# A change to a kernel

A Trainium2 kernel in raw Bass for eight cores. Each change is traced through the code before it is run; then its result is given, and at the end why.

## The inputs

From the reference program:

~~~python
D_MODEL = 1024
BATCH = 8
SEQ = 2048
DEPTH = 1
CHUNK = 64
SSD_HEADS = 16
SSD_HEAD_DIM = 64
SSD_INNER = SSD_HEADS * SSD_HEAD_DIM
SSD_GROUPS = 2
SSD_STATE = 128
SSD_CONV = 4
SSD_SCAN_CHUNK = CHUNK
CONV_DIM = SSD_INNER + 2 * SSD_GROUPS * SSD_STATE
SB_HEADS = 16
SB_HEAD_DIM = 64
SB_INNER = SB_HEADS * SB_HEAD_DIM
SB_BLOCK = 128
N_BRANCH = 2
IN_SIZES = (SSD_INNER, CONV_DIM, SSD_HEADS, SB_INNER, SB_INNER, SB_INNER, SB_INNER, N_BRANCH * D_MODEL)
IN_COLS = sum(IN_SIZES)
EPS = 1e-6
def setup_inputs(seed: int = 0) -> dict:
    key = jax.random.key(seed)
    ks = jax.random.split(key, 16)
    f32 = jnp.float32
    x = jax.random.normal(ks[0], (BATCH, SEQ, D_MODEL), f32)
    norm_pre = 1.0 + 0.05 * jax.random.normal(ks[1], (DEPTH, D_MODEL), f32)
    w_in = jax.random.normal(ks[2], (DEPTH, D_MODEL, IN_COLS), f32) * D_MODEL ** -0.5
    b_gate = 0.02 * jax.random.normal(ks[3], (DEPTH, N_BRANCH * D_MODEL), f32)
    conv_w = jax.random.normal(ks[4], (DEPTH, SSD_CONV, CONV_DIM), f32) * SSD_CONV ** -0.5
    conv_b = 0.02 * jax.random.normal(ks[5], (DEPTH, CONV_DIM), f32)
    u = jax.random.uniform(ks[6], (DEPTH, SSD_HEADS), f32)
    dt0 = jnp.exp(u * (math.log(0.1) - math.log(0.001)) + math.log(0.001))
    dt_bias = dt0 + jnp.log(-jnp.expm1(-dt0))
    a_log = jnp.log(jax.random.uniform(ks[7], (DEPTH, SSD_HEADS), f32, 1.0, 16.0))
    d_skip = 1.0 + 0.05 * jax.random.normal(ks[8], (DEPTH, SSD_HEADS), f32)
    ssd_norm = 1.0 + 0.05 * jax.random.normal(ks[9], (DEPTH, SSD_INNER), f32)
    w_ssd_proj = jax.random.normal(ks[10], (DEPTH, SSD_INNER, D_MODEL), f32) * SSD_INNER ** -0.5
    w_sb_proj = jax.random.normal(ks[11], (DEPTH, SB_INNER, D_MODEL), f32) * SB_INNER ** -0.5
    w_out = jax.random.normal(ks[12], (DEPTH, D_MODEL, D_MODEL), f32) * D_MODEL ** -0.5
    norm_post = 1.0 + 0.05 * jax.random.normal(ks[13], (DEPTH, D_MODEL), f32)
    return {"x": x, "norm_pre": norm_pre, "w_in": w_in, "b_gate": b_gate,
            "conv_w": conv_w, "conv_b": conv_b, "dt_bias": dt_bias, "a_log": a_log,
            "d_skip": d_skip, "ssd_norm": ssd_norm, "w_ssd_proj": w_ssd_proj,
            "w_sb_proj": w_sb_proj, "w_out": w_out, "norm_post": norm_post}
~~~

## The kernel

This version passes the check below. Parts that the changes do not touch are left out, as marked.

~~~python
import numpy as np
import concourse.bass as bass
import concourse.mybir as mybir
from concourse.bass_utils import run_bass_kernel_spmd
F32 = mybir.dt.float32
BF16 = mybir.dt.bfloat16
AF = mybir.ActivationFunctionType
ALU = mybir.AluOpType
L = 2048
D = 1024
NT = 16
EPS = 1e-6
NDMA = 24
C_ZSSD, C_XBC, C_DT, C_Q, C_K, C_V, C_ZSB, C_G = 0, 1024, 2560, 2576, 3600, 4624, 5648, 6672
class Op:
    __slots__ = ("eng", "idx", "signal", "semval")
    def __init__(self, eng, idx):
        self.eng = eng
# ... lines 19 to 21 left out
class Buf:
    __slots__ = ("wr", "rd", "excl")
    def __init__(self, excl=False):
        self.wr = None
        self.rd = {}
        self.excl = excl
class Sched:
    ENG = ["pe", "act", "dve", "pool", "sp"]
    def __init__(self, nc):
# ... lines 31 to 34 left out
        self.sem = {n: nc.alloc_semaphore("s_" + n) for n in ["pe", "act", "dve", "pool"]}
# ... lines 36 to 40 left out
    def _deps(self, eng, reads, writes, extra=()):
        deps = {}
        def add(o):
# ... lines 44 to 70 left out
    def op(self, eng, fn, r=(), w=()):
        waits = self._deps(eng, r, w)
        o = Op(eng, self.cnt[eng])
        self.cnt[eng] += 1
        self.prog[eng].append(("op", waits, fn, o))
        for b in r:
            b.rd[eng] = o
        for b in w:
            b.wr = o
            b.rd = {}
        return o
    def dma(self, q, out, in_, r=(), w=()):
        half = NDMA // 2
        if q == "pool":
            j = half + self.drr_sw % half
            self.drr_sw += 1
        else:
            j = self.drr % half
            self.drr += 1
        key = "dma%d" % j
        extra = [self.dlast[j]] if self.dlast[j] is not None else []
        waits = self._deps(q, r, w, extra)
        o = Op(key, self.dcnt[j])
        self.dcnt[j] += 1
        o.signal = True
        o.semval = 16 * (o.idx + 1)
        self.dlast[j] = o
        self.prog[q].append(("dma", waits, (out, in_, j), o))
        for b in r:
            b.rd[key] = o
        for b in w:
            b.wr = o
            b.rd = {}
        return o
    def wait_ops(self, eng, ops):
        waits = self._deps(eng, (), (), ops)
        self.prog[eng].append(("wait", waits, None, None))
    def fence(self):
        last = []
        for n in ["pe", "act", "dve", "pool"]:
            for kind, waits, fn, o in reversed(self.prog[n]):
                if kind == "op":
                    last.append(o)
                    break
        last += [o for o in self.dlast if o is not None]
        for n in self.ENG:
            self.wait_ops(n, last)
    def _semh(self, o):
        if o.eng.startswith("dma"):
            return self.dsem[int(o.eng[3:])]
        return self.sem[o.eng]
    def emit(self):
# ... lines 123 to 140 left out
        with nc.Block() as block:
            @block.tensor
            def _(e):
                run("pe", e)
            @block.scalar
            def _(e):
                run("act", e)
            @block.vector
            def _(e):
                run("dve", e)
            @block.gpsimd
            def _(e):
                run("pool", e)
            @block.sync
            def _(e):
                run("sp", e)
def make_consts():
    a = np.arange(128)
    ident = (a[:, None] == a[None, :]).astype(np.float32)
# ... lines 160 to 166 left out
NCONST = 7
(CI_ID, CI_LE, CI_GT, CI_ONES, CI_NEGGE, CI_NEGONES, CI_MASKM) = range(7)
def build(dbg=None, upto="all"):
    nc = bass.Bass("TRN2", target_bir_lowering=False)
    dbg = dbg or []
    def din(name, shape):
        return nc.dram_tensor(name, list(shape), F32, kind="ExternalInput").ap()
    x_d = din("x", [L, D])
# ... lines 175 to 178 left out
    cst_d = din("cst", [128, NCONST * 128])
    npre_d = din("npre_pc", [128, 8])
    npost_d = din("npost_bc", [128, D])
    ssdn_d = din("ssdn_bc", [128, D])
    bgate_d = din("bgate_pc", [128, 16])
    convw_d = din("convw_pc", [128, 48])
    convb_d = din("convb_pc", [128, 12])
    hv_d = din("headvec_bc", [128, 48])
    y_d = nc.dram_tensor("y", [L, D], F32, kind="ExternalOutput").ap()
    dbg_d = {}
    for name, shape in dbg:
        dbg_d[name] = nc.dram_tensor("dbg_" + name, list(shape), F32, kind="ExternalOutput").ap()
    K = Sched(nc)
    def sb(name, shape, dt=F32):
        return nc.alloc_sbuf_tensor(name, list(shape), dt)
    cf = sb("cf", [128, NCONST * 128], F32)
    cb = sb("cb", [128, NCONST * 128], BF16)
    B_cf, B_cb = Buf(), Buf()
    def CF(i):
        return cf[:, i * 128:(i + 1) * 128]
# ... lines 199 to 211 stand in the diff
    ps = [psall[:, i, :] for i in range(8)]
# ... lines 213 to 227 stand in the diff
    wrr = [0]
    w_in_v = w_in.rearrange("(c p) e -> p c e", p=128)
    def load_w(segs, src=None):
        i = wrr[0] % 2
        wrr[0] += 1
        srcv = w_in_v if src is None else src
        off = 0
        ops = []
        for si, (c0, n) in enumerate(segs):
            if si == 0:
                o = K.dma("pool", wst[i][:, :, off:off + n], srcv[:, :, c0:c0 + n], w=B_wst[i])
            else:
                o = K.dma("pool", wst[i][:, :, off:off + n], srcv[:, :, c0:c0 + n])
            ops.append(o)
            off += n
        for s in range(4):
# ... lines 244 to 300 stand in the diff
        nc.sbuf_base, nc.sbuf_top = m
    def finish(dumps):
        for it in dumps:
            if it is None:
                continue
            name, ap, bufs = it
            out_ops.append(K.dma("sp", dbg_d[name], ap, r=bufs))
        K.wait_ops("sp", out_ops)
        K.emit()
        return nc
    def dump_bf(name, src_ap, shape, bufs):
        dst = dbg_d[name]
        if len(shape) == 3:
# ... lines 314 to 323 stand in the diff
        for c in range(8):
            K.op("pe", lambda e, c=c: e.matmul(ps[bank][:], lhsT=wt[:, c, coff:coff + 128],
                                                rhs=hT[:, c, g * 512:(g + 1) * 512], start=(c == 0), stop=(c == 7)),
                 r=list(bw) + hT_bufs(g), w=[B_ps[bank]])
    def proj_tok(wt, bw, coff, ncols, t, out_ap, bank):
        for c in range(8):
# ... lines 330 to 335 stand in the diff
    Btok = sb("Btok", [128, NT, 256], BF16)
    B_Btok = [Buf() for _ in range(NT)]
    BT = sb("BT", [128, 2, L], BF16)
# ... lines 339 to 488 stand in the diff
    B_xw = [Buf(), Buf()]
    msc = sb("msc", [128, 256])
    B_msc = Buf()
    seg = [sb("seg%d" % i, [128, 16, 128]) for i in range(2)]
    B_seg = [[Buf(), Buf()] for _ in range(2)]
    def load_seg(c):
        K.dma("sp", seg[c % 2][:].rearrange("p h l -> p (h l)"),
              cs_dr[c * 16:(c + 1) * 16, :].rearrange("h l -> (h l)").unsqueeze(0).to_broadcast([128, 2048]),
              r=[B_csd], w=B_seg[c % 2])
    load_seg(0)
    attnT = sb("attnT", [128, 16, 128], BF16)
    B_attn = [Buf() for _ in range(16)]
# ... lines 501 to 505 left out
    B_gn = [Buf(), Buf()]
# ... lines 507 to 509 left out
    B_prevbf = [Buf(), Buf()]
    sst = sb("sst", [128, 8])
    B_sst = [Buf(), Buf()]
    B_sst2 = Buf()
    def front(c):
        tok = slice(c * 128, (c + 1) * 128)
        xw_, bxw = xw[c % 2], B_xw[c % 2]
# ... lines 517 to 522 stand in the diff
            r=bsg + [B_cs], w=bsg)
        K.op("dve", lambda e: e.tensor_scalar(out=sg[:], in0=sg[:], scalar1=60.0, scalar2=None, op0=ALU.min), r=bsg, w=bsg)
        yield
        for g in range(2):
            K.op("act", lambda e, g=g: e.activation(out=sg[:, g * 8:(g + 1) * 8, :], in_=sg[:, g * 8:(g + 1) * 8, :], func=AF.Exp),
                 r=[bsg[g]], w=[bsg[g]])
        for g in range(2):
            K.op("pe", lambda e, g=g: e.matmul(ps[2][:, g * 128:(g + 1) * 128], lhsT=BT[:, g, tok], rhs=CT[:, g, tok],
                                               start=True, stop=True),
                 r=[B_BT[g], B_CT[g]], w=[B_ps[2]])
        K.op("dve", lambda e: e.tensor_tensor(out=msc[:].rearrange("p (g l) -> p g l", g=2),
                                              in0=ps[2][:, 0:256].rearrange("p (g l) -> p g l", g=2),
                                              in1=CF(CI_LE).unsqueeze(1).to_broadcast([128, 2, 128]), op=ALU.mult),
             r=[B_ps[2], B_cf], w=[B_msc])
        yield
        K.op("dve", lambda e: e.tensor_tensor(
            out=xw_[:].rearrange("p (h d) -> p h d", h=16), in0=xs_tok[:, c, :].rearrange("p (h d) -> p h d", h=16),
            in1=dts[:, 6, c, :].unsqueeze(2).to_broadcast([128, 16, 64]), op=ALU.mult),
            r=[B_xs[c], B_dts], w=[bxw])
        yield
# ... lines 543 to 549 stand in the diff
                out=attnT[:, g * 8:(g + 1) * 8, :], in0=sg[:, g * 8:(g + 1) * 8, :],
                in1=msc[:, g * 128:(g + 1) * 128].unsqueeze(1).to_broadcast([128, 8, 128]), op=ALU.mult),
                r=[bsg[g], B_msc], w=B_attn[g * 8:(g + 1) * 8])
            yield
            for h in range(g * 8, g * 8 + 8):
                K.op("pe", lambda e, h=h, g=g: e.matmul(
                    ps[5 + g][:, (h % 8) * 64:(h % 8 + 1) * 64], lhsT=attnT[:, h, :], rhs=xs_tok[:, c, h * 64:(h + 1) * 64],
                    start=True, stop=True), r=[B_attn[h], B_xs[c]], w=[B_ps[5 + g]])
            yield
        for g in range(2):
            K.op("dve", lambda e, g=g: e.tensor_tensor(out=yA_[:, g * 512:(g + 1) * 512], in0=ps[5 + g][:],
                                                       in1=yA_[:, g * 512:(g + 1) * 512], op=ALU.add),
                 r=[B_ps[5 + g], byA[g]], w=[byA[g]])
            yield
    def back(c):
        tok = slice(c * 128, (c + 1) * 128)
        s_, bs_ = sz[c % 2], B_sz[c % 2]
        xw_, bxw = xw[c % 2], B_xw[c % 2]
        yA_, byA = yA[c % 2], B_yA[c % 2]
        if c > 0:
            for g in range(2):
# ... lines 571 to 573 left out
                K.op("dve", lambda e, g=g: e.tensor_tensor(
# ... lines 575 to 577 left out
                    r=[B_ps[7], B_exa], w=[B_yB[g]])
                yield
        if c < NT - 1:
            for g in range(2):
                bank = 1 if g == 0 else 7
                K.op("pe", lambda e, g=g, bank=bank: e.matmul(
                    ps[bank][:], lhsT=Btok[:, c, g * 128:(g + 1) * 128], rhs=xw_[:, g * 512:(g + 1) * 512], start=True, stop=True),
                    r=[B_Btok[c], bxw], w=[B_ps[bank]])
                pv = prev[:, g * 512:(g + 1) * 512]
                if c == 0:
                    K.op("dve", lambda e, pv=pv, bank=bank: e.tensor_copy(out=pv, in_=ps[bank][:]), r=[B_ps[bank]], w=[B_prev[g]])
                else:
                    K.op("dve", lambda e, pv=pv, g=g: e.tensor_tensor(
                        out=pv.rearrange("p (h d) -> p h d", h=8), in0=pv.rearrange("p (h d) -> p h d", h=8),
                        in1=exa[:, c, 32 + g * 8:32 + (g + 1) * 8].unsqueeze(2).to_broadcast([128, 8, 64]), op=ALU.mult),
                        r=[B_prev[g], B_exa], w=[B_prev[g]])
                    K.op("dve", lambda e, pv=pv, bank=bank: e.tensor_tensor(out=pv, in0=ps[bank][:], in1=pv, op=ALU.add),
                         r=[B_ps[bank], B_prev[g]], w=[B_prev[g]])
# ... lines 596 to 606 stand in the diff
                K.op("dve", lambda e, hs=hs: e.tensor_tensor(out=yA_[:, hs], in0=yA_[:, hs], in1=yB[:, hs], op=ALU.add),
                     r=[byA[g], B_yB[g]], w=[byA[g]])
                yield
        for g in range(2):
            hs = slice(g * 512, (g + 1) * 512)
            K.op("dve", lambda e, hs=hs: e.tensor_tensor(out=yA_[:, hs], in0=yA_[:, hs], in1=s_[:, hs], op=ALU.mult),
                 r=[byA[g], bs_[g]], w=[byA[g]])
            yield
        for g in range(2):
            K.op("act", lambda e, g=g: e.activation(out=yB[:, g * 512:(g + 1) * 512], in_=yA_[:, g * 512:(g + 1) * 512],
                                                    func=AF.Square, accum_out=sst[:, g:g + 1]),
                 r=[byA[g]], w=[B_yB[g], B_sst[g]])
        K.op("act", lambda e: e.activation(out=sst[:, 2:4], in_=sst[:, 0:2], func=AF.Ln, bias=EPS, scale=1.0 / 512),
             r=B_sst, w=[B_sst2])
        K.op("act", lambda e: e.activation(out=sst[:, 4:6], in_=sst[:, 2:4], func=AF.Exp, scale=-0.5), r=[B_sst2], w=[B_sst2])
        yield
        for g in range(2):
# ... lines 624 to 630 stand in the diff
                                                  identity=CB(CI_ID)), r=[B_gn[i // 4], B_cb], w=[B_ps[0]])
        K.op("act", lambda e: e.activation(out=xs_tok[:, c, :], in_=psbf(0), func=AF.Copy), r=[B_ps[0]], w=[B_xs[c]])
        yield
    def interleave(gens, weights):
        active = [[g, w] for g, w in zip(gens, weights)]
        while active:
            for it in list(active):
                for _ in range(it[1]):
# ... lines 639 to 644 left out
    for c in range(NT):
# ... lines 646 to 683 left out
    def inproj_qk(hp, wt, bw):
        par, j = hp % 2, hp % 2
        for g in range(4):
            for kind in range(2):
                proj_feat(wt, bw, kind * 256 + j * 128, g, 7)
                dst, bd = ((kT, B_k), (qT, B_q))[1 - kind]
# ... lines 690 to 697 left out
    def inproj_all():
        for qt in range(4):
            if qt == 0:
                wt, bw = pre_w["ip0a"]
                wt2, bw2 = pre_w["ip0b"]
            else:
                wt, bw = load_w([(C_Q + qt * 256, 256), (C_K + qt * 256, 256)])
# ... lines 705 to 713 left out
    def bg_step(cur):
        k_ = len(done)
# ... lines 716 to 726 left out
    for hp in range(8):
        for Qs in ((3, 0), (2, 1)):
            blocks = []
            fs = 0
            for u, Q in enumerate(Qs):
                nblk = 4 * Q + 4
                for idx in range(nblk):
                    c = nblk - 1 - idx
                    i = c - 4 * Q
                    T = dict(hp=hp, Q=Q, u=u, idx=idx, c=c, i=i, q0=max(i, 0) * 128, fs=None)
# ... lines 737 to 745 left out
    def prep(T):
        hp, q0, c, Q, idx = T["hp"], T["q0"], T["c"], T["Q"], T["idx"]
        par = hp % 2
        b0 = 2 * (T["n"] % 3)
# ... lines 750 to 752 left out
        for a_ in range(2):
# ... lines 754 to 795 left out
    def act(T):
        q0 = T["q0"]
        b0 = 2 * (T["n"] % 3)
        if T["ph"] == 0:
            dst, bd = slot_ap(T)
            fn = AF.Softplus
        else:
            dst, bd = wtb[T["n"] % 3][:, :, q0:512], B_wt[T["n"] % 3]
# ... lines 804 to 813 left out
        for a_ in range(2):
# ... lines 815 to 853 left out
    for hf in range(2):
# ... lines 855 to 859 left out
    for i2 in range(2):
        wt, bw = pre_w["zsb%d" % i2]
        for j in range(4):
            hp = i2 * 4 + j
            for g in range(4):
                k_ = (j * 4 + g) % 2
                bank = 4 * k_
# ... lines 867 to 874 left out
    B_gs = [Buf(), Buf()]
    tt = [sb("tt%d" % i, [128, 512]) for i in range(2)]
    B_tt = [Buf(), Buf()]
    for d in range(8):
        wt, bw = load_w([(C_G + d * 128, 128), (C_G + 1024 + d * 128, 128)])
        if d == 5:
            K.dma("pool", wA[:, :, 0:512], wout_v[:, :, 0:512], w=[B_wA[0]])
        for g in range(4):
            st = (d * 4 + g) % 2
            ba, bb_, bg1, bg2 = 4 * st, 4 * st + 1, 4 * st + 2, 4 * st + 3
            yb = B_xs[4 * g:4 * g + 4]
# ... lines 886 to 889 left out
            ogb = [B_og[hp][a][g] for hp in range(8) for a in range(2)]
            for c in range(8):
                K.op("pe", lambda e, c=c, bb_=bb_, d=d, g=g: e.matmul(
                    ps[bb_][:], lhsT=wB[:, c, d * 128:(d + 1) * 128], rhs=ogT[:, c, g * 512:(g + 1) * 512],
                    start=(c == 0), stop=(c == 7)), r=[B_wB[d // 4]] + ogb, w=[B_ps[bb_]])
            proj_feat(wt, bw, 0, g, bg1)
            proj_feat(wt, bw, 128, g, bg2)
# ... lines 897 to 903 stand in the diff
                                                            op=ALU.add), r=[B_tt[0], B_tt[1]], w=B_mg[4 * g:4 * g + 4])
# ... lines 905 to 910 stand in the diff
    B_fin = [Buf()]
    junk2 = sb("junk2", [128, 512], BF16)
    B_junk2 = Buf()
    st2 = sb("st2", [128, 4 * NT])
    B_st2 = [Buf() for _ in range(NT)]
    for t0_ in range(2):
        K.dma("sp", xb2[t0_][:], x_d[t0_ * 128:(t0_ + 1) * 128, :], w=[B_xb2[t0_]])
    def fin_mm(t):
        b0 = 2 * (t % 3)
        for hf in range(2):
            for c in range(8):
                K.op("pe", lambda e, c=c, hf=hf, bank=b0 + hf: e.matmul(
                    ps[bank][:], lhsT=mergedT[:, c, t * 128:(t + 1) * 128], rhs=wA[:, c, hf * 512:(hf + 1) * 512],
                    start=(c == 0), stop=(c == 7)), r=[B_wA[hf], B_mg[t]], w=[B_ps[b0 + hf]])
    def fin_stats(t):
        b0 = 2 * (t % 3)
        for hf in range(2):
            K.op("act", lambda e, hf=hf, bank=b0 + hf: e.activation(out=junk2[:], in_=ps[bank][:],
                                                                    func=AF.Square, accum_out=st2[:, 4 * t + hf:4 * t + hf + 1]),
                 r=[B_ps[b0 + hf]], w=[B_junk2, B_st2[t]])
        K.op("dve", lambda e: e.tensor_tensor(out=st2[:, 4 * t + 2:4 * t + 3], in0=st2[:, 4 * t:4 * t + 1],
                                              in1=st2[:, 4 * t + 1:4 * t + 2], op=ALU.add), r=[B_st2[t]], w=[B_st2[t]])
        K.op("act", lambda e: e.activation(out=st2[:, 4 * t + 3:4 * t + 4], in_=st2[:, 4 * t + 2:4 * t + 3], func=AF.Ln,
                                           bias=EPS, scale=1.0 / D), r=[B_st2[t]], w=[B_st2[t]])
        K.op("act", lambda e: e.activation(out=st2[:, 4 * t + 2:4 * t + 3], in_=st2[:, 4 * t + 3:4 * t + 4], func=AF.Exp,
                                           scale=-0.5), r=[B_st2[t]], w=[B_st2[t]])
    def fin_apply(t):
        xt, bx = xb2[t % 3], B_xb2[t % 3]
        if t + 2 < NT:
            K.dma("sp", xb2[(t + 2) % 3][:], x_d[(t + 2) * 128:(t + 3) * 128, :], w=[B_xb2[(t + 2) % 3]])
        f_, bf_ = fin[0], B_fin[0]
        b0 = 2 * (t % 3)
        for hf in range(2):
# ... lines 944 to 950 stand in the diff
    fin_mm(1)
    fin_stats(0)
    for t in range(NT):
        if t + 2 < NT:
            fin_mm(t + 2)
        if t + 1 < NT:
            fin_stats(t + 1)
        fin_apply(t)
    K.wait_ops("sp", out_ops)
# ... lines 960 to 991 left out
~~~

## The check

Each version is built for the chip and then run in the instruction-level simulator with its race detector on. The run must end, and the outputs must be finite and agree with the reference within bounds. A version can fail by a data race, a semaphore race, a deadlock, NaN or inf, wrong values, a read of memory that it has not written, or a refusal by the build. The simulator fills memory that was never written with NaN and refuses most reads of bytes that still belong to an earlier tile.

## Change 1, to the kernel above

~~~diff
--- before.py
+++ after.py
@@ -199,13 +199,11 @@
     def CB(i):
         return cb[:, i * 128:(i + 1) * 128]
     npre = sb("npre", [128, 8])
-    npost = sb("npost", [128, D])
-    ssdn = sb("ssdn", [128, D])
     bgate = sb("bgate", [128, 16])
     convw = sb("convw", [128, 48])
     convb = sb("convb", [128, 12])
     hv = sb("hv", [128, 48])
-    B_par = Buf()
+    B_npre, B_bgate, B_convw, B_convb, B_hv, B_npost, B_ssdn = [Buf() for _ in range(7)]
     hT = sb("hT", [128, 8, L], BF16)
     B_hT = [Buf() for _ in range(NT)]
     psall = nc.alloc_psum_tensor("ps", [128, 8, 512], F32)
@@ -213,15 +211,6 @@
     B_ps = [Buf(excl=True) for _ in range(8)]
     def psbf(i):
         return ps[i].bitcast(BF16)
-    def load_consts():
-        K.dma("pool", cb[:], cst_d, w=[B_cb])
-        K.dma("sp", cf[:], cst_d, w=[B_cf])
-        ops_ = []
-        for t_, d_ in [(npre, npre_d), (npost, npost_d), (ssdn, ssdn_d), (bgate, bgate_d),
-                       (convw, convw_d), (convb, convb_d), (hv, hv_d)]:
-            ops_.append(K.dma("sp", t_[:], d_))
-        B_par.wr = ops_[-1]
-        return ops_
     out_ops = []
     wst = [sb("wst%d" % i, [128, 8, 512], BF16) for i in range(2)]
     B_wst = [[Buf() for _ in range(4)] for _ in range(2)]
@@ -244,57 +233,6 @@
             B_wst[i][s].wr = ops[s] if s < len(ops) else ops[0]
         return wst[i], B_wst[i]
     pre_w = {}
-    mA = (nc.sbuf_base, nc.sbuf_top)
-    xbuf = [sb("xbuf%d" % i, [128, D]) for i in range(4)]
-    B_xbuf = [Buf(), Buf(), Buf(), Buf()]
-    hb = [sb("hb%d" % i, [128, D], BF16) for i in range(2)]
-    B_hb = [Buf(), Buf()]
-    junk = sb("junk", [128, D], BF16)
-    B_junk = Buf()
-    stat = sb("stat", [128, 3 * NT])
-    B_stat = [Buf() for _ in range(NT)]
-    def a_stats(t):
-        xt, bx = xbuf[t % 4], B_xbuf[t % 4]
-        K.dma("sp", xt[:], x_d[t * 128:(t + 1) * 128, :], w=[bx])
-        ss = stat[:, 3 * t:3 * t + 1]
-        rms = stat[:, 3 * t + 1:3 * t + 2]
-        rstd = stat[:, 3 * t + 2:3 * t + 3]
-        K.op("dve", lambda e: e.scalar_tensor_tensor(out=junk[:], in0=xt[:], scalar=1.0, in1=xt[:], op0=ALU.mult, op1=ALU.mult,
-                                                     accum_out=ss), r=[bx], w=[B_junk, B_stat[t]])
-        K.op("act", lambda e: e.activation(out=rms, in_=ss, func=AF.Sqrt, bias=EPS, scale=1.0 / D),
-             r=[B_stat[t]], w=[B_stat[t]])
-        K.op("dve", lambda e: e.reciprocal(out=rstd, in_=rms), r=[B_stat[t]], w=[B_stat[t]])
-    def a_apply(t):
-        xt, bx = xbuf[t % 4], B_xbuf[t % 4]
-        rstd = stat[:, 3 * t + 2:3 * t + 3]
-        h_, bh = hb[t % 2], B_hb[t % 2]
-        K.op("act", lambda e: e.activation(out=h_[:], in_=xt[:], func=AF.Copy, scale=rstd), r=[bx, B_stat[t]], w=[bh])
-        pi = t % 2
-        for c in range(8):
-            K.op("pe", lambda e, c=c: e.transpose(out=psbf(pi)[:, c * 128:(c + 1) * 128],
-                                                  in_=h_[:, c * 128:(c + 1) * 128], identity=CB(CI_ID)),
-                 r=[bh, B_cb], w=[B_ps[pi]])
-    def a_evac(t):
-        pi = t % 2
-        K.op("dve", lambda e: e.tensor_tensor(
-            out=hT[:, :, t * 128:(t + 1) * 128],
-            in0=psbf(pi).rearrange("p (c l) -> p c l", c=8),
-            in1=npre[:, :].unsqueeze(2).to_broadcast([128, 8, 128]), op=ALU.mult),
-            r=[B_ps[pi], B_par], w=[B_hT[t]])
-    a_stats(0)
-    a_stats(1)
-    par_ops = load_consts()
-    pre_w["c1"] = load_w([(C_XBC, 512)])
-    K.wait_ops("dve", par_ops)
-    K.wait_ops("act", par_ops)
-    K.wait_ops("pe", par_ops)
-    for t in range(-1, NT):
-        if 0 <= t + 2 < NT:
-            a_stats(t + 2)
-        if 0 <= t + 1 < NT:
-            a_apply(t + 1)
-        if t >= 0:
-            a_evac(t)
     def mark():
         return (nc.sbuf_base, nc.sbuf_top)
     def release(m):
@@ -314,10 +252,6 @@
             dst = dst.rearrange("p (a b) -> p a b", a=shape[1])
         out_ops.append(K.dma("pool", dst, src_ap, r=bufs))
         return None
-    if upto == "A":
-        return finish([dump_bf("hT", hT[:], [128, 8, L], B_hT)])
-    K.fence()
-    release(mA)
     def hT_bufs(g):
         return B_hT[4 * g:4 * g + 4]
     def proj_feat(wt, bw, coff, g, bank):
@@ -330,6 +264,13 @@
             K.op("pe", lambda e, c=c: e.matmul(out_ap, lhsT=hT[:, c, t * 128:(t + 1) * 128],
                                                 rhs=wt[:, c, coff:coff + ncols], start=(c == 0), stop=(c == 7)),
                  r=list(bw) + [B_hT[t]], w=[B_ps[bank]])
+    def copy_op(eng, out_ap, in_ap, r, w):
+        if eng == "act":
+            K.op("act", lambda e: e.activation(out=out_ap, in_=in_ap, func=AF.Copy), r=r, w=w)
+        else:
+            K.op(eng, lambda e: e.tensor_copy(out=out_ap, in_=in_ap), r=r, w=w)
+    mhalf = sb("mhalf", [128, 2])
+    B_mhalf = Buf()
     xs_tok = sb("xs_tok", [128, NT, 1024], BF16)
     B_xs = [Buf() for _ in range(NT)]
     mC = mark()
@@ -339,150 +280,260 @@
     B_BT = [Buf(), Buf()]
     CT = sb("CT", [128, 2, L], BF16)
     B_CT = [Buf(), Buf()]
+    region = sb("region", [128, 4 * D])
+    dts = region[:, 0:1792].rearrange("p (k t h) -> p k t h", k=7, t=NT)
+    B_dts = Buf()
+    exa = region[:, 1792:2560].rearrange("p (t k) -> p t k", t=NT)
+    B_exa = Buf()
+    csT = region[:, 2560:2816].rearrange("p (k l) -> p k l", k=2)
+    B_csT = Buf()
+    aneg = region[:, 2816:2832]
+    B_aneg = Buf()
+    B_cs = Buf()
+    cs_dr = nc.dram_tensor("cs_rows", [256, 128], F32).ap()
+    B_csd = Buf()
+    sz_dr = nc.dram_tensor("sz_rows", [L, 1024], BF16).ap()
+    B_szd = [Buf() for _ in range(NT)]
+    mC1 = mark()
+    xbuf = [region[:, i * D:(i + 1) * D] for i in range(4)]
+    B_xbuf = [Buf(), Buf(), Buf(), Buf()]
+    hb = [sb("hb%d" % i, [128, D], BF16) for i in range(2)]
+    B_hb = [Buf(), Buf()]
+    junk = sb("junk", [128, D], BF16)
+    B_junk = Buf()
+    stat = sb("stat", [128, 2 * NT])
+    B_stat = [Buf() for _ in range(NT)]
     wz = sb("wz", [128, 8, 1040], BF16)
     B_wz = [Buf(), Buf(), Buf()]
-    K.dma("pool", wz[:, :, 1024:1040], w_in_v[:, :, C_DT:C_DT + 16], w=[B_wz[2]])
-    K.dma("pool", wz[:, :, 0:512], w_in_v[:, :, 0:512], w=[B_wz[0]])
-    K.dma("pool", wz[:, :, 512:1024], w_in_v[:, :, 512:1024], w=[B_wz[1]])
-    mC1 = mark()
     xraw = [sb("xraw%d" % i, [128, 3 + L]) for i in range(3)]
     B_xraw = [[Buf() for _ in range(5)] for _ in range(3)]
     acc = [sb("acc%d" % i, [128, L]) for i in range(2)]
     B_acc = [Buf(), Buf()]
     xcT = [sb("xcT%d" % i, [128, L], BF16) for i in range(2)]
     B_xcT = [Buf(), Buf()]
-    for i in range(3):
-        K.op("pool", lambda e, i=i: e.memset(xraw[i][:, 0:3], 0.0), w=[B_xraw[i][4]])
-    evq = [0]
-    def evac_eng():
-        evq[0] += 1
-        return "act" if evq[0] % 2 == 0 else "dve"
-    def copy_op(eng, out_ap, in_ap, r, w):
-        if eng == "act":
-            K.op("act", lambda e: e.activation(out=out_ap, in_=in_ap, func=AF.Copy), r=r, w=w)
-        else:
-            K.op(eng, lambda e: e.tensor_copy(out=out_ap, in_=in_ap), r=r, w=w)
-    c1w = {}
-    def projC(cbk):
-        if cbk == 0:
-            c1w["wt"], c1w["bw"] = pre_w["c1"]
-        elif cbk % 4 == 0:
-            c1w["wt"], c1w["bw"] = load_w([(C_XBC + (cbk // 4) * 512, 512)])
-        wt, bw = c1w["wt"], c1w["bw"]
-        j = cbk % 4
+    zst = [sb("zst%d" % i, [128, 1024], BF16) for i in range(2)]
+    B_zst = [[Buf(), Buf()] for _ in range(2)]
+    def a_load(t):
+        K.dma("sp", xbuf[t % 4], x_d[t * 128:(t + 1) * 128, :], w=[B_xbuf[t % 4]])
+    def a_stats(t):
+        xt, bx = xbuf[t % 4], B_xbuf[t % 4]
+        ss = stat[:, 2 * t:2 * t + 1]
+        rstd = stat[:, 2 * t + 1:2 * t + 2]
+        K.op("act", lambda e: e.activation(out=junk[:], in_=xt, func=AF.Square, scale=1.0 / 32.0, accum_out=ss),
+             r=[bx], w=[B_junk, B_stat[t]])
+        K.op("pool", lambda e: e.tensor_scalar(out=ss, in0=ss, scalar1=EPS, scalar2=None, op0=ALU.add),
+             r=[B_stat[t]], w=[B_stat[t]])
+        K.op("pool", lambda e: e.tensor_tensor(out=rstd, in0=ss, in1=mhalf[:, 0:1], op=ALU.pow),
+             r=[B_stat[t], B_mhalf], w=[B_stat[t]])
+    def a_apply(t):
+        xt, bx = xbuf[t % 4], B_xbuf[t % 4]
+        rstd = stat[:, 2 * t + 1:2 * t + 2]
+        h_, bh = hb[t % 2], B_hb[t % 2]
+        K.op("act", lambda e: e.activation(out=h_[:], in_=xt, func=AF.Copy, scale=rstd), r=[bx, B_stat[t]], w=[bh])
+        pi = t % 2
+        for c in range(8):
+            K.op("pe", lambda e, c=c: e.transpose(out=psbf(pi)[:, c * 128:(c + 1) * 128],
+                                                  in_=h_[:, c * 128:(c + 1) * 128], identity=CB(CI_ID)),
+                 r=[bh, B_cb], w=[B_ps[pi]])
+    def a_evac(t):
+        pi = t % 2
+        K.op("dve", lambda e: e.tensor_tensor(
+            out=hT[:, :, t * 128:(t + 1) * 128],
+            in0=psbf(pi).rearrange("p (c l) -> p c l", c=8),
+            in1=npre[:, :].unsqueeze(2).to_broadcast([128, 8, 128]), op=ALU.mult),
+            r=[B_ps[pi], B_npre], w=[B_hT[t]])
+    xw_blk = {}
+    def proj_g(cbk, g, eng):
+        wt, bw = xw_blk[cbk // 4]
         xi = cbk % 3
-        xr = xraw[xi]
-        for g in range(4):
-            bank = 2 + (cbk * 4 + g) % 4
-            proj_feat(wt, bw, j * 128, g, bank)
-            copy_op("act", xr[:, 3 + g * 512:3 + (g + 1) * 512], ps[bank][:], [B_ps[bank]], [B_xraw[xi][g]])
-    def convC(cbk):
-        xi = cbk % 3
-        ai = cbk % 2
-        xr = xraw[xi]
-        a_ = acc[ai]
+        bank = 2 + (cbk * 4 + g) % 4
+        proj_feat(wt, bw, (cbk % 4) * 128, g, bank)
+        copy_op(eng, xraw[xi][:, 3 + g * 512:3 + (g + 1) * 512], ps[bank][:], [B_ps[bank]], [B_xraw[xi][g]])
+    def z_unit(u):
+        t, hf = u // 2, u % 2
+        bank = 6 + hf
+        proj_tok(wz, [B_wz[hf]], hf * 512, 512, t, ps[bank][:], bank)
+        zs, bz = zst[t % 2], B_zst[t % 2]
+        K.op("act", lambda e: e.activation(out=zs[:, hf * 512:(hf + 1) * 512], in_=ps[bank][:], func=AF.Silu),
+             r=[B_ps[bank]], w=[bz[hf]])
+        if hf == 1:
+            K.dma("sp", sz_dr[t * 128:(t + 1) * 128, :], zs[:], r=bz, w=[B_szd[t]])
+    def ident(cbk):
+        xr, a_ = xraw[cbk % 3], acc[cbk % 2]
         K.op("act", lambda e: e.activation(
             out=a_[:], in_=xr[:, 3:3 + L], func=AF.Identity,
             scale=convw[:, cbk * 4 + 3:cbk * 4 + 4], bias=convb[:, cbk:cbk + 1]),
-            r=B_xraw[xi] + [B_par], w=[B_acc[ai]])
+            r=B_xraw[cbk % 3] + [B_convw, B_convb], w=[B_acc[cbk % 2]])
+    def taps(cbk):
+        xr, a_ = xraw[cbk % 3], acc[cbk % 2]
         for tap in (2, 1, 0):
             K.op("dve", lambda e, tap=tap: e.scalar_tensor_tensor(
                 out=a_[:], in0=xr[:, tap:tap + L], scalar=convw[:, cbk * 4 + tap:cbk * 4 + tap + 1],
                 in1=a_[:], op0=ALU.mult, op1=ALU.add),
-                r=B_xraw[xi] + [B_par, B_acc[ai]], w=[B_acc[ai]])
-        if cbk + 2 < 12:
-            projC(cbk + 2)
+                r=B_xraw[cbk % 3] + [B_convw, B_acc[cbk % 2]], w=[B_acc[cbk % 2]])
+    def conv_dst(cbk):
         if cbk < 8:
-            dst, bd = xcT[ai][:], B_xcT[ai]
-        elif cbk < 10:
-            dst, bd = BT[:, cbk - 8, :], B_BT[cbk - 8]
-        else:
-            dst, bd = CT[:, cbk - 10, :], B_CT[cbk - 10]
-        K.op("act", lambda e: e.activation(out=dst, in_=a_[:], func=AF.Silu), r=[B_acc[ai]], w=[bd])
+            return xcT[cbk % 2][:], B_xcT[cbk % 2]
         if cbk < 10:
-            for half in range(2):
-                pi = half
-                for i in range(8):
-                    t = half * 8 + i
-                    K.op("pe", lambda e, pi=pi, i=i, t=t: e.transpose(
-                        out=psbf(pi)[:, i * 128:(i + 1) * 128], in_=dst[:, t * 128:(t + 1) * 128],
-                        identity=CB(CI_ID)), r=[bd, B_cb], w=[B_ps[pi]])
-                if cbk < 8:
-                    oap = xs_tok[:, half * 8:(half + 1) * 8, cbk * 128:(cbk + 1) * 128]
-                    wb_ = B_xs[half * 8:(half + 1) * 8]
-                else:
-                    oap = Btok[:, half * 8:(half + 1) * 8, (cbk - 8) * 128:(cbk - 7) * 128]
-                    wb_ = B_Btok[half * 8:(half + 1) * 8]
-                copy_op("dve" if half == 0 else "act", oap, psbf(pi).rearrange("p (t l) -> p t l", t=8), [B_ps[pi]], wb_)
-    projC(0)
-    projC(1)
-    for cbk in range(12):
-        convC(cbk)
+            return BT[:, cbk - 8, :], B_BT[cbk - 8]
+        return CT[:, cbk - 10, :], B_CT[cbk - 10]
+    def silu(cbk):
+        dst, bd = conv_dst(cbk)
+        K.op("act", lambda e: e.activation(out=dst, in_=acc[cbk % 2][:], func=AF.Silu), r=[B_acc[cbk % 2]], w=[bd])
+    def trans(cbk):
+        if cbk >= 10:
+            return
+        src, bs = conv_dst(cbk)
+        for half in range(2):
+            for i in range(8):
+                t = half * 8 + i
+                K.op("pe", lambda e, half=half, i=i, t=t: e.transpose(
+                    out=psbf(half)[:, i * 128:(i + 1) * 128], in_=src[:, t * 128:(t + 1) * 128],
+                    identity=CB(CI_ID)), r=[bs, B_cb], w=[B_ps[half]])
+    def trans_evac(cbk):
+        if cbk >= 10:
+            return
+        for half in range(2):
+            ts_ = slice(half * 8, (half + 1) * 8)
+            if cbk < 8:
+                oap, wb_ = xs_tok[:, ts_, cbk * 128:(cbk + 1) * 128], B_xs[ts_]
+            else:
+                oap, wb_ = Btok[:, ts_, (cbk - 8) * 128:(cbk - 7) * 128], B_Btok[ts_]
+            copy_op("dve", oap, psbf(half).rearrange("p (t l) -> p t l", t=8), [B_ps[half]], wb_)
+    def dt_proj():
+        for t in range(NT):
+            proj_tok(wz, [B_wz[2]], 1024, 16, t, ps[6][:, t * 16:(t + 1) * 16], 6)
+        K.op("dve", lambda e: e.tensor_tensor(out=dts[:, 0, :, :], in0=ps[6][:, 0:NT * 16].rearrange("p (t h) -> p t h", t=NT),
+                                              in1=hv[:, 0:16].unsqueeze(1).to_broadcast([128, NT, 16]), op=ALU.add),
+             r=[B_ps[6], B_hv], w=[B_dts] + B_xbuf)
+        K.op("dve", lambda e: e.tensor_scalar(out=dts[:, 2, :, :], in0=dts[:, 0, :, :], scalar1=-1.0, scalar2=None, op0=ALU.mult),
+             r=[B_dts], w=[B_dts])
+        K.op("dve", lambda e: e.tensor_tensor(out=dts[:, 1, :, :], in0=dts[:, 0, :, :], in1=dts[:, 2, :, :], op=ALU.min),
+             r=[B_dts], w=[B_dts])
+    def dt_soft():
+        K.op("act", lambda e: e.activation(out=aneg, in_=hv[:, 16:32], func=AF.Exp), r=[B_hv], w=[B_aneg] + B_xbuf)
+        K.op("act", lambda e: e.activation(out=dts[:, 2, :, :], in_=dts[:, 1, :, :], func=AF.Exp, scale=1.0),
+             r=[B_dts], w=[B_dts])
+        K.op("act", lambda e: e.activation(out=dts[:, 3, :, :], in_=dts[:, 2, :, :], func=AF.Ln, bias=1.0, scale=1.0),
+             r=[B_dts], w=[B_dts])
+        K.op("dve", lambda e: e.tensor_scalar(out=aneg, in0=aneg, scalar1=-1.0, scalar2=None, op0=ALU.mult),
+             r=[B_aneg], w=[B_aneg])
+        K.op("dve", lambda e: e.scalar_tensor_tensor(out=dts[:, 4, :, :].rearrange("p t h -> p (t h)"),
+                                                     in0=dts[:, 0, :, :].rearrange("p t h -> p (t h)"), scalar=0.0,
+                                                     in1=dts[:, 3, :, :].rearrange("p t h -> p (t h)"),
+                                                     op0=ALU.max, op1=ALU.add), r=[B_dts], w=[B_dts])
+        K.op("dve", lambda e: e.tensor_tensor(out=dts[:, 5, :, :], in0=dts[:, 4, :, :],
+                                              in1=aneg.unsqueeze(1).to_broadcast([128, NT, 16]), op=ALU.mult),
+             r=[B_dts, B_aneg], w=[B_dts])
+        K.op("dve", lambda e: e.tensor_scalar(out=dts[:, 2, :, :], in0=dts[:, 4, :, :], scalar1=1e-18, scalar2=None, op0=ALU.max),
+             r=[B_dts], w=[B_dts])
+    def dt_cum():
+        for t in range(NT):
+            bank = 6 + t // 8
+            for k_, ci in enumerate((CI_LE, CI_GT, CI_ONES)):
+                col = (t % 8) * 48 + k_ * 16
+                K.op("pe", lambda e, bank=bank, col=col, ci=ci, t=t: e.matmul(
+                    ps[bank][:, col:col + 16], lhsT=CF(ci), rhs=dts[:, 5, t, :], start=True, stop=True),
+                    r=[B_cf, B_dts], w=[B_ps[bank]])
+        K.op("act", lambda e: e.activation(out=dts[:, 1, :, :], in_=dts[:, 2, :, :], func=AF.Ln), r=[B_dts], w=[B_cs, B_dts])
+        for hb_ in range(2):
+            K.op("act", lambda e, hb_=hb_: e.activation(
+                out=exa[:, hb_ * 8:(hb_ + 1) * 8, :].rearrange("p t k -> p (t k)"), in_=ps[6 + hb_][:, 0:384], func=AF.Exp),
+                r=[B_ps[6 + hb_]], w=[B_exa] + B_xbuf)
+        for hb_ in range(2):
+            K.op("dve", lambda e, hb_=hb_: e.tensor_copy(
+                out=dts[:, 0, hb_ * 8:(hb_ + 1) * 8, :],
+                in_=ps[6 + hb_][:, 0:384].rearrange("p (t k) -> p t k", t=8)[:, :, 0:16]), r=[B_ps[6 + hb_]], w=[B_cs, B_dts])
+    def dt_rows():
+        K.op("dve", lambda e: e.tensor_tensor(out=dts[:, 2, :, :], in0=dts[:, 0, :, :], in1=dts[:, 1, :, :], op=ALU.subtract),
+             r=[B_cs, B_dts], w=[B_cs, B_dts])
+        K.op("dve", lambda e: e.tensor_tensor(out=dts[:, 6, :, :], in0=dts[:, 4, :, :], in1=exa[:, :, 16:32], op=ALU.mult),
+             r=[B_dts, B_exa], w=[B_dts])
+        for k_ in range(2):
+            K.op("pe", lambda e, k_=k_: e.transpose(
+                out=ps[6][:, k_ * 128:(k_ + 1) * 128], in_=dts[:, 0, k_ * 8:(k_ + 1) * 8, :].rearrange("p t h -> p (t h)"),
+                identity=CF(CI_ID)), r=[B_cs, B_cf], w=[B_ps[6]])
+        K.op("dve", lambda e: e.tensor_copy(out=csT, in_=ps[6][:, 0:256].rearrange("p (k l) -> p k l", k=2)),
+             r=[B_ps[6]], w=[B_csT] + B_xbuf)
+        K.dma("sp", cs_dr.rearrange("(k p) l -> p k l", k=2), csT, r=[B_csT], w=[B_csd])
+    K.op("pool", lambda e: e.memset(mhalf[:], -0.5), w=[B_mhalf])
+    a_load(0)
+    K.dma("pool", cb[:], cst_d, w=[B_cb])
+    K.dma("sp", npre[:], npre_d, w=[B_npre])
+    a_load(1)
+    a_load(2)
+    a_load(3)
+    K.dma("sp", convw[:], convw_d, w=[B_convw])
+    K.dma("sp", convb[:], convb_d, w=[B_convb])
+    xw_blk[0] = load_w([(C_XBC, 512)])
+    for i in range(3):
+        K.op("pool", lambda e, i=i: e.memset(xraw[i][:, 0:3], 0.0), w=[B_xraw[i][4]])
+    a_stats(0)
+    a_stats(1)
+    for t in range(-1, NT):
+        if 0 <= t + 2 < NT and t >= 0:
+            a_stats(t + 2)
+        if 0 <= t + 1 < NT:
+            a_apply(t + 1)
+            if t + 5 < NT:
+                a_load(t + 5)
+        if t >= 0:
+            a_evac(t)
+        if t == 6:
+            xw_blk[1] = load_w([(C_XBC + 512, 512)])
+        if t == 11:
+            K.dma("pool", wz[:, :, 1024:1040], w_in_v[:, :, C_DT:C_DT + 16], r=[B_hT[10]], w=[B_wz[2]])
+            for hf in range(2):
+                K.dma("pool", wz[:, :, hf * 512:(hf + 1) * 512], w_in_v[:, :, hf * 512:(hf + 1) * 512], w=[B_wz[hf]])
+        if t >= 4 and t % 4 < 3:
+            proj_g(t % 4, t // 4 - 1, "dve" if t % 4 == 1 else "act")
+    K.dma("sp", hv[:], hv_d, w=[B_hv])
+    K.dma("sp", cf[:], cst_d, w=[B_cf])
+    K.dma("sp", bgate[:], bgate_d, w=[B_bgate])
+    for cbk in range(3):
+        proj_g(cbk, 3, "act")
+    if upto == "A":
+        return finish([dump_bf("hT", hT[:], [128, 8, L], B_hT)])
+    zq = list(range(32))
+    def z_units(n):
+        for _ in range(n):
+            if zq:
+                z_unit(zq.pop(0))
+    ident(0)
+    for i in range(12):
+        taps(i)
+        if i + 1 < 12:
+            ident(i + 1)
+        nb = i + 2
+        if 3 <= nb < 12:
+            proj_g(nb, 0, "act")
+            proj_g(nb, 1, "act")
+            if nb == 4:
+                xw_blk[2] = load_w([(C_XBC + 1024, 512)])
+        if i >= 1:
+            trans(i - 1)
+            trans_evac(i - 1)
+        if 3 <= nb < 12:
+            z_units(1)
+            proj_g(nb, 2, "act")
+            proj_g(nb, 3, "act")
+            z_units(1)
+        if i == 1:
+            dt_proj()
+        elif i == 2:
+            dt_soft()
+        elif i == 3:
+            dt_cum()
+        elif i == 4:
+            dt_rows()
+        if i == 0 or i >= 10:
+            z_units(4 if i == 0 else 5)
+        silu(i)
+    trans(11)
     K.fence()
     release(mC1)
-    dts = sb("dts", [128, 7, NT, 16])
-    B_dts = Buf()
-    exa = sb("exa", [128, NT, 48])
-    B_exa = Buf()
-    aneg = sb("aneg", [128, 16])
-    B_aneg = Buf()
-    K.op("act", lambda e: e.activation(out=aneg[:], in_=hv[:, 16:32], func=AF.Exp), r=[B_par], w=[B_aneg])
-    K.op("dve", lambda e: e.tensor_scalar(out=aneg[:], in0=aneg[:], scalar1=-1.0, scalar2=None, op0=ALU.mult),
-         r=[B_aneg], w=[B_aneg])
-    for t in range(NT):
-        proj_tok(wz, [B_wz[2]], 1024, 16, t, ps[2][:, t * 16:(t + 1) * 16], 2)
-    K.op("dve", lambda e: e.tensor_tensor(out=dts[:, 0, :, :], in0=ps[2][:, 0:NT * 16].rearrange("p (t h) -> p t h", t=NT),
-                                          in1=hv[:, 0:16].unsqueeze(1).to_broadcast([128, NT, 16]), op=ALU.add),
-         r=[B_ps[2], B_par], w=[B_dts])
-    K.op("dve", lambda e: e.tensor_scalar(out=dts[:, 2, :, :], in0=dts[:, 0, :, :], scalar1=-1.0, scalar2=None, op0=ALU.mult),
-         r=[B_dts], w=[B_dts])
-    K.op("dve", lambda e: e.tensor_tensor(out=dts[:, 1, :, :], in0=dts[:, 0, :, :], in1=dts[:, 2, :, :], op=ALU.min),
-         r=[B_dts], w=[B_dts])
-    K.op("act", lambda e: e.activation(out=dts[:, 2, :, :], in_=dts[:, 1, :, :], func=AF.Exp, scale=1.0),
-         r=[B_dts], w=[B_dts])
-    K.op("act", lambda e: e.activation(out=dts[:, 3, :, :], in_=dts[:, 2, :, :], func=AF.Ln, bias=1.0, scale=1.0),
-         r=[B_dts], w=[B_dts])
-    K.op("dve", lambda e: e.scalar_tensor_tensor(out=dts[:, 4, :, :].rearrange("p t h -> p (t h)"),
-                                                 in0=dts[:, 0, :, :].rearrange("p t h -> p (t h)"), scalar=0.0,
-                                                 in1=dts[:, 3, :, :].rearrange("p t h -> p (t h)"),
-                                                 op0=ALU.max, op1=ALU.add), r=[B_dts], w=[B_dts])
-    K.op("dve", lambda e: e.tensor_tensor(out=dts[:, 5, :, :], in0=dts[:, 4, :, :],
-                                          in1=aneg[:, :].unsqueeze(1).to_broadcast([128, NT, 16]), op=ALU.mult),
-         r=[B_dts, B_aneg], w=[B_dts])
-    for t in range(NT):
-        bank = 3 + t // 8
-        for k_, ci in enumerate((CI_LE, CI_GT, CI_ONES)):
-            col = (t % 8) * 48 + k_ * 16
-            K.op("pe", lambda e, bank=bank, col=col, ci=ci, t=t: e.matmul(
-                ps[bank][:, col:col + 16], lhsT=CF(ci), rhs=dts[:, 5, t, :], start=True, stop=True),
-                r=[B_cf, B_dts], w=[B_ps[bank]])
-    for hb_ in range(2):
-        K.op("act", lambda e, hb_=hb_: e.activation(
-            out=exa[:, hb_ * 8:(hb_ + 1) * 8, :].rearrange("p t k -> p (t k)"), in_=ps[3 + hb_][:, 0:384], func=AF.Exp),
-            r=[B_ps[3 + hb_]], w=[B_exa])
-    K.op("dve", lambda e: e.tensor_tensor(out=dts[:, 6, :, :], in0=dts[:, 4, :, :], in1=exa[:, :, 16:32], op=ALU.mult),
-         r=[B_dts, B_exa], w=[B_dts])
-    B_cs = Buf()
-    for hb_ in range(2):
-        K.op("dve", lambda e, hb_=hb_: e.tensor_copy(
-            out=dts[:, 0, hb_ * 8:(hb_ + 1) * 8, :],
-            in_=ps[3 + hb_][:, 0:384].rearrange("p (t k) -> p t k", t=8)[:, :, 0:16]), r=[B_ps[3 + hb_], B_dts], w=[B_cs])
-    csT = sb("csT", [128, 2, 128])
-    B_csT = Buf()
-    for k_ in range(2):
-        K.op("pe", lambda e, k_=k_: e.transpose(
-            out=ps[5][:, k_ * 128:(k_ + 1) * 128], in_=dts[:, 0, k_ * 8:(k_ + 1) * 8, :].rearrange("p t h -> p (t h)"),
-            identity=CF(CI_ID)), r=[B_cs, B_cf], w=[B_ps[5]])
-    K.op("dve", lambda e: e.tensor_copy(out=csT[:], in_=ps[5][:, 0:256].rearrange("p (k l) -> p k l", k=2)),
-         r=[B_ps[5]], w=[B_csT])
-    cs_dr = nc.dram_tensor("cs_rows", [256, 128], F32).ap()
-    B_csd = Buf()
-    K.dma("sp", cs_dr.rearrange("(k p) l -> p k l", k=2), csT[:], r=[B_csT], w=[B_csd])
-    K.op("dve", lambda e: e.tensor_scalar(out=dts[:, 2, :, :], in0=dts[:, 4, :, :], scalar1=1e-18, scalar2=None, op0=ALU.max),
-         r=[B_dts], w=[B_cs])
-    K.op("act", lambda e: e.activation(out=dts[:, 1, :, :], in_=dts[:, 2, :, :], func=AF.Ln), r=[B_cs], w=[B_cs])
-    K.op("dve", lambda e: e.tensor_tensor(out=dts[:, 2, :, :], in0=dts[:, 0, :, :], in1=dts[:, 1, :, :], op=ALU.subtract),
-         r=[B_cs], w=[B_cs])
+    ssdn = sb("ssdn", [128, D])
+    K.dma("sp", ssdn[:], ssdn_d, w=[B_ssdn])
     sz = [sb("sz%d" % i, [128, 1024], BF16) for i in range(2)]
     B_sz = [[Buf(), Buf()], [Buf(), Buf()]]
     xw = [sb("xw%d" % i, [128, 1024], BF16) for i in range(2)]
@@ -517,6 +568,7 @@
         yA_, byA = yA[c % 2], B_yA[c % 2]
         if c + 1 < NT:
             load_seg(c + 1)
+        K.dma("sp", sz[c % 2][:], sz_dr[c * 128:(c + 1) * 128, :], r=[B_szd[c]], w=B_sz[c % 2])
         sg, bsg = seg[c % 2], B_seg[c % 2]
         K.op("dve", lambda e: e.tensor_tensor(
             out=sg[:], in0=sg[:], in1=dts[:, 2, c, :].unsqueeze(2).to_broadcast([128, 16, 128]), op=ALU.subtract),
@@ -543,7 +595,7 @@
         K.op("dve", lambda e: e.tensor_tensor(
             out=yA_[:].rearrange("p (h d) -> p h d", h=16), in0=xs_tok[:, c, :].rearrange("p (h d) -> p h d", h=16),
             in1=hv[:, 32:48].unsqueeze(2).to_broadcast([128, 16, 64]), op=ALU.mult),
-            r=[B_xs[c], B_par], w=byA)
+            r=[B_xs[c], B_hv], w=byA)
         yield
         for g in range(2):
             K.op("dve", lambda e, g=g: e.tensor_tensor(
@@ -596,11 +648,6 @@
                 K.op("act", lambda e, pv=pv, g=g: e.activation(out=prevbf[:, g * 512:(g + 1) * 512], in_=pv, func=AF.Copy),
                      r=[B_prev[g]], w=[B_prevbf[g]])
                 yield
-        for hf in range(2):
-            proj_tok(wz, [B_wz[hf]], hf * 512, 512, c, ps[hf][:], hf)
-            K.op("act", lambda e, hf=hf: e.activation(out=s_[:, hf * 512:(hf + 1) * 512], in_=ps[hf][:], func=AF.Silu),
-                 r=[B_ps[hf]], w=[bs_[hf]])
-        yield
         if c > 0:
             for g in range(2):
                 hs = slice(g * 512, (g + 1) * 512)
@@ -624,7 +671,7 @@
             K.op("dve", lambda e, g=g: e.scalar_tensor_tensor(
                 out=gn[:, g * 512:(g + 1) * 512], in0=yA_[:, g * 512:(g + 1) * 512], scalar=sst[:, 4 + g:5 + g],
                 in1=ssdn[:, g * 512:(g + 1) * 512], op0=ALU.mult, op1=ALU.mult),
-                r=[byA[g], B_sst2, B_par], w=[B_gn[g]])
+                r=[byA[g], B_sst2, B_ssdn], w=[B_gn[g]])
             yield
         for i in range(8):
             K.op("pe", lambda e, i=i: e.transpose(out=psbf(0)[:, i * 128:(i + 1) * 128], in_=gn[:, i * 128:(i + 1) * 128],
@@ -897,7 +944,7 @@
             for k_, (bg, bo) in enumerate(((bg1, ba), (bg2, bb_))):
                 K.op("act", lambda e, k_=k_, bg=bg, d=d: e.activation(
                     out=gs[k_][:], in_=ps[bg][:], func=AF.Sigmoid, bias=bgate[:, k_ * 8 + d:k_ * 8 + d + 1], scale=1.0),
-                    r=[B_ps[bg], B_par], w=[B_gs[k_]])
+                    r=[B_ps[bg], B_bgate], w=[B_gs[k_]])
                 K.op("dve", lambda e, k_=k_, bo=bo: e.tensor_tensor(out=tt[k_][:], in0=ps[bo][:], in1=gs[k_][:], op=ALU.mult),
                      r=[B_ps[bo], B_gs[k_]], w=[B_tt[k_]])
             K.op("dve", lambda e, d=d, g=g: e.tensor_tensor(out=mergedT[:, d, g * 512:(g + 1) * 512], in0=tt[0][:], in1=tt[1][:],
@@ -905,6 +952,8 @@
     K.dma("pool", wA[:, :, 512:1024], wout_v[:, :, 512:1024], w=[B_wA[1]])
     K.fence()
     release(mF1)
+    npost = sb("npost", [128, D])
+    K.dma("sp", npost[:], npost_d, w=[B_npost])
     xb2 = [sb("xb2_%d" % i, [128, D]) for i in range(3)]
     B_xb2 = [Buf(), Buf(), Buf()]
     fin = [sb("fin0", [128, D])]
@@ -944,7 +993,7 @@
             K.op("dve", lambda e, hf=hf, bank=b0 + hf: e.scalar_tensor_tensor(
                 out=f_[:, hf * 512:(hf + 1) * 512], in0=ps[bank][:], scalar=st2[:, 4 * t + 2:4 * t + 3],
                 in1=npost[:, hf * 512:(hf + 1) * 512],
-                op0=ALU.mult, op1=ALU.mult), r=[B_ps[b0 + hf], B_st2[t], B_par], w=[bf_])
+                op0=ALU.mult, op1=ALU.mult), r=[B_ps[b0 + hf], B_st2[t], B_npost], w=[bf_])
         K.op("dve", lambda e: e.tensor_tensor(out=xt[:], in0=f_[:], in1=xt[:], op=ALU.add), r=[bf_, bx], w=[bx])
         out_ops.append(K.dma("sp", y_d[t * 128:(t + 1) * 128, :], xt[:], r=[bx]))
     fin_mm(0)
~~~

### Trace

1. The hunks in order.
 - 199: `npost` and `ssdn` leave the global area, and `B_par` splits into seven Bufs.
 - 213: `load_consts` goes.
 - 244: the old norm phase goes, with the `xbuf`, `hb`, `junk` and `stat` allocations and three `wait_ops`.
 - 314: the first fence and `release(mA)` go.
 - 330: `copy_op` moves up and `mhalf` is new.
 - 339: the norm, conv, z and dt work is merged. `region` holds `xbuf`, then `dts`, `exa`, `csT` and `aneg`. `sz_dr` and `zst` are new, and banks 0 to 7 are redistributed.
 - 517: `front` loads `sz` from DRAM.
 - 543, 624, 897, 944: Buf names change.
 - 596: the z projection leaves `back`.
 - 905: `npost` is allocated and loaded late.

2. Parameters. The removed `wait_ops` covered all seven loads.
 - Each load now names its own Buf: `npre` is read under `B_npre`, `convw` and `convb` under `B_convw, B_convb`, `hv` under `B_hv`, `bgate` under `B_bgate`.
 - `K.dma("sp", hv[:], ...)` is appended before `dt_proj`, and `cf` before `dt_cum`.
 - `ssdn` and `npost` load after a fence, so the freed bytes have no outstanding users, and their readers name `B_ssdn` and `B_npost`.
 - Every changed read has a named writer earlier in the program.

3. Space during the merged norm, conv, z and dt work, per partition, in bytes.
 - Persistent: `cf` 3584, `cb` 1792, small parameters and `mhalf` 536, `hT` 32768, `wst` 16384, `xs_tok` 32768. That is 87832.
 - `Btok`, `BT`, `CT` 24576 and `region` 16384 bring it to 128792.
 - `hb` 4096, `junk` 2048, `stat` 128, `wz` 16640, `xraw` 3 × 8204 = 24612, `acc` 16384, `xcT` 8192, `zst` 4096 bring it to 204988, about 200.2 KiB.
 - The Trainium skill's SBUF page gives about 208 KiB usable on trn2. About 7.8 KiB remains at that point, more than small alignment padding needs.
 - After `release(mC1)`, `region` plus `ssdn` take 20 KiB where `wz`, `dts`, `exa`, `aneg`, `csT` and the two global vectors took about 35 KiB. The later phase does not grow.

4. Norm loop. Is any `xbuf` slot overwritten early, or any stat skipped?
 - Loads 0 to 3 precede the loop; `a_stats(0)` and `a_stats(1)` precede it too.
 - At t=-1 the guard `t >= 0` skips a repeat of stat 1. `a_apply(0)` is followed by `a_load(4)` into slot 0.
 - At t=6: `a_stats(8)`, `a_apply(7)`, `a_load(11)` into slot 3, the slot tile 7 has just left.
 - At t=10, `a_load(15)` is the last load; at t=14, `a_apply(15)`; at t=15 only the evacuation.
 - Both readers are ACT ops with `bx` in `r`, and the load has `w=[B_xbuf[t % 4]]`. The reuse is ordered.

5. The new reciprocal root. `Square` with `scale=1.0 / 32.0` sums x²/1024, the mean; `EPS` is added, then `op=ALU.pow` with -0.5 from `mhalf`.
 - `mhalf` is memset under `B_mhalf`, which the pow reads. All operands are fp32 in SBUF, so the no-PSUM rule for GpSimd is kept.
 - The Pool add and pow are adjacent, and both name `B_stat[t]`. Each Q7 core touches only its own 16 partitions, so the cross-core hazard of the Trainium skill's GPSIMD page does not arise. Whether `_deps` emits a same-engine wait is in left-out lines.
 - Is `pow` legal in a GpSimd `tensor_tensor`? The Trainium skill does not say. The engine runs software kernels, so nothing printed refuses it. This stays open as a residual build risk.

6. Early projections. At t=4,5,6, `proj_g(0..2, 0)` needs `hT` tiles 0 to 3; at t=8,9,10 group 1 needs tiles 4 to 7; at t=12,13,14 group 2 needs tiles 8 to 11. Each was evacuated before, and `hT_bufs(g)` is in `r`. Group 3 follows the loop. Banks are 2+g, away from transpose banks 0 and 1.

7. Weights. Block 0 goes to slot 0, block 1 to slot 1 at t=6, block 2 to slot 0 at i=2, when nb=4. The last reader of block 0 is `proj_g(3, 3)`, appended at i=1, and `w=B_wst[i]` orders the load after it. Block 1 first serves cbk 4 at i=2, and block 2 serves cbk 8 at i=6.

8. Conv pipeline.
 - i=0: `taps(0)`, `ident(1)`, four z units, `silu(0)`.
 - i=1: `taps(1)`, `ident(2)`, groups of cbk 3 into `xraw[0]`, whose readers `ident(0)` and `taps(0)` are already appended.
 - i=5: cbk 7 goes into `xraw[1]`, last read for cbk 4; `ident(6)` writes `acc[0]` after `silu(4)`.
 - i=11: `taps(11)`, `trans(10)` returns at once, five z units, `silu(11)`.
 - `silu(i)` writes `xcT[i % 2]` after `trans(i-2)`, appended in iteration i-1. `trans(9)` and its evacuation run at i=10, so `Btok` is complete. Dependencies always name earlier appended ops, so no cycle forms among the queues.

9. The z units: 4 + 9 × 2 + 5 + 5 = 32, so every `sz_dr` row is written. `zst[t % 2]` is reused two tiles later; the store has `r=bz`, and the ACT write has `w=[bz[hf]]`, so the reuse waits for the DMA. Both sides are bf16, so the SP queue makes no cast.

10. `region` aliasing. `dts` spans columns 0 to 1791, `exa` to 2559, `csT` to 2815, `aneg` to 2831: `xbuf` slots 0, 1 and 2. Could a late norm read see dt data?
 - The first writes carry `w=[B_dts] + B_xbuf`, `[B_aneg] + B_xbuf`, `[B_exa] + B_xbuf` and `[B_csT] + B_xbuf`. All ACT reads of all four slots are waited for.

11. dt values. `dts[2]` is the exponential until `dts[3]` is taken, then the 1e-18 clamp; `dts[1]` becomes its log; `dts[0]` becomes the cumulative sum only after `dts[4]` used it.
 - The copy writes `[B_cs, B_dts]`, the subtraction reads both, and the transposes read `B_cs`.
 - `dts[6]` reads `dts[4]` and `exa` under `B_dts, B_exa`. The arithmetic equals the old order.
 - The `dt_proj` groups in bank 6 follow one after another, each opened with `start=(c == 0)` and closed with `stop=(c == 7)`. The Trainium skill's PSUM page says a new first matmul clears bits, not data, so earlier columns survive.
 - Bank 6 and 7 traffic between `z_unit`, `dt_proj`, `dt_cum` and `dt_rows` is tied to `B_ps[6]` and `B_ps[7]`, built with `excl=True`.

12. Back phase. `front(c)` loads `sz[c % 2]` with `r=[B_szd[c]], w=B_sz[c % 2]`; `back(c)` multiplies with `bs_[g]` in `r`. The driver loop is left out, but `xw[c % 2]` and `yA[c % 2]` need the same distance between `front(c)` and `back(c-2)`, and they are also written in `front` and read in `back`. The released `wz` has no printed reader after `mC1`.

13. Weighing. No certain fault was found. The riskiest new memory access is the overlay of `dts`, `exa`, `csT` and `aneg` on the x tiles, closed by `+ B_xbuf` on each first write. The open items are the unseen legality of Pool `pow` and left-out uses of removed names. The forecast is a pass.

Verdict before the run: it passes the check (chance of passing: 82 in 100).

### Result

The version passed the check. It also gave the right result on a Trainium2 chip.

## Why change 1 passed

A near version was refused by the build:

~~~text
AssertionError: tensor_scalar on nc.gpsimd: op0=add and op1=pow must each be one of bypass, add, subtract, mult, max, min, is_equal, is_gt, is_ge, is_le, is_lt, the Pool engine's TENSOR_SCALAR op set (neuron-cc: NCC_IXCG966 "Instruction engine check failed (Pool)"; a bit-vector op pair is a Vector-engine-only form there, NCC_IBIR766). not_equal and the bit-vector ops run on nc.vector.tensor_scalar; divide, pow, mod and abs_max on neither engine's tensor_scalar
  line 151, in emit: @block.gpsimd
  line 153, in _: run("pool", e)
  line 135, in run: ins = fn(e)
[cut]
~~~

From that version to this one:

~~~diff
--- before.py
+++ after.py
@@ -270,4 +270,6 @@
         else:
             K.op(eng, lambda e: e.tensor_copy(out=out_ap, in_=in_ap), r=r, w=w)
+    mhalf = sb("mhalf", [128, 2])
+    B_mhalf = Buf()
     xs_tok = sb("xs_tok", [128, NT, 1024], BF16)
     B_xs = [Buf() for _ in range(NT)]
@@ -320,6 +322,8 @@
         K.op("act", lambda e: e.activation(out=junk[:], in_=xt, func=AF.Square, scale=1.0 / 32.0, accum_out=ss),
              r=[bx], w=[B_junk, B_stat[t]])
-        K.op("pool", lambda e: e.tensor_scalar(out=rstd, in0=ss, scalar1=EPS, scalar2=-0.5, op0=ALU.add, op1=ALU.pow),
+        K.op("pool", lambda e: e.tensor_scalar(out=ss, in0=ss, scalar1=EPS, scalar2=None, op0=ALU.add),
              r=[B_stat[t]], w=[B_stat[t]])
+        K.op("pool", lambda e: e.tensor_tensor(out=rstd, in0=ss, in1=mhalf[:, 0:1], op=ALU.pow),
+             r=[B_stat[t], B_mhalf], w=[B_stat[t]])
     def a_apply(t):
         xt, bx = xbuf[t % 4], B_xbuf[t % 4]
@@ -453,4 +457,5 @@
              r=[B_ps[6]], w=[B_csT] + B_xbuf)
         K.dma("sp", cs_dr.rearrange("(k p) l -> p k l", k=2), csT, r=[B_csT], w=[B_csd])
+    K.op("pool", lambda e: e.memset(mhalf[:], -0.5), w=[B_mhalf])
     a_load(0)
     K.dma("pool", cb[:], cst_d, w=[B_cb])
~~~

The easiest place to break was `a_stats`, where the reciprocal root moved to the Pool engine. The near version issued `op0=ALU.add, op1=ALU.pow` in one `tensor_scalar`, and the build stopped: each op must be in the Pool TENSOR_SCALAR set, which contains `add` but not `pow`. The message adds that `pow` runs on neither engine's `tensor_scalar`. That rule comes from the message.

This version keeps only `op0=ALU.add` there, with `scalar2=None`, and raises to the power with `tensor_tensor(out=rstd, in0=ss, in1=mhalf[:, 0:1], op=ALU.pow)`. The accepted build shows that this form is allowed. The exponent now comes from memory: `mhalf` is allocated beside `copy_op`, outside the released region, filled with -0.5 under `w=[B_mhalf]` before the first `a_stats`, and read with `r=[B_stat[t], B_mhalf]`. All operands are [128,1] in SBUF, so GpSimd touches no PSUM. Both Pool ops start at partition 0, so of Pool's own writes each Q7 core reads only those it made itself; the sum in `ss` comes from ScalarE and is tracked by `B_stat[t]`.

The other new risk, `dts`, `exa`, `csT` and `aneg` over the x tiles, is held by `+ B_xbuf` on their first writes.

The trace in hindsight. Step 5 looked at the deciding place: it split the add from the pow, matched `mhalf` to its memset and left the legality of the Pool `tensor_tensor` pow open. The accepted build settles that doubt. Step 13 called the overlay the riskiest new memory access and kept the pow as an open item; the near version's refusal lay in the pow, and the overlay was closed correctly by step 10. The sums recount: 204988 bytes, 32 z units, the last load 15 at t=10. Step 12 rested on a left-out driver loop, and step 5 on an unseen `_deps`; the simulator pass bears both out for this version, and one correct chip run is consistent with them.

To carry over. When a change moves arithmetic to the Pool engine, check each ALU op against the op set of that exact instruction form: here `pow` was refused in `tensor_scalar` but accepted in `tensor_tensor`, whose exponent tile then needs a tracked write before the first read.
